# Turning the attention probability tiles of the window and long-range branches with 32×32 vector transposes and SBUF-to-SBUF DMA moves, with a new schedule for their parts and products

A Trainium2 kernel in Tile, reviewed for correctness before it was run.

## The reference

~~~python
import jax, jax.numpy as jnp
from jax import lax
import numpy as np
D_MODEL = 1024
BATCH = 1
SEQ = 1024
DEPTH = 1
MEM_LEN = 256
HEAD_DIM = 64
NSA_HEADS = 8
NSA_GROUPS = 2
NSA_HPG = NSA_HEADS // NSA_GROUPS
NSA_WIDTH = NSA_HEADS * HEAD_DIM
KV_WIDTH = NSA_GROUPS * HEAD_DIM
CMP_BLOCK = 32
CMP_STRIDE = 16
CMP_HIDDEN = 256
SLC_BLOCK = 64
SLC_TOPK = 16
WINDOW = 512
NSA_Q_BLOCK = 64
FORCE = 1e6
CONV_WIDTH = 512
CONV_KSIZE = 31
MEM_HEADS = 4
MEM_HEAD_DIM = 128
MEM_WIDTH = MEM_HEADS * MEM_HEAD_DIM
N_BRANCH = 3
D_FF = -(-8 * D_MODEL // (3 * 256)) * 256
IN_COLS = NSA_WIDTH + 6 * KV_WIDTH + 3 * NSA_HEADS + 2 * CONV_WIDTH + MEM_WIDTH + N_BRANCH * D_MODEL
RMS_EPS = 1e-6
LN_EPS = 1e-5
kernel_name = "nsa_conformer_memxattn_gated_hybrid"
def rms_norm(x, g):
    xf = x.astype(jnp.float32)
    y = xf * lax.rsqrt(jnp.mean(xf * xf, axis=-1, keepdims=True) + RMS_EPS)
    return (y * g.astype(jnp.float32)).astype(x.dtype)
def layer_norm(x, g, b):
    xf = x.astype(jnp.float32)
    mu = jnp.mean(xf, axis=-1, keepdims=True)
    var = jnp.mean(jnp.square(xf - mu), axis=-1, keepdims=True)
    y = (xf - mu) * lax.rsqrt(var + LN_EPS) * g.astype(jnp.float32) + b.astype(jnp.float32)
    return y.astype(x.dtype)
def masked_softmax(s, mask):
    s = jnp.where(mask, s.astype(jnp.float32), -jnp.inf)
    m = jnp.max(s, axis=-1, keepdims=True)
    m = jnp.where(jnp.isfinite(m), m, 0.0)
    e = jnp.exp(s - m)
    den = jnp.sum(e, axis=-1, keepdims=True)
    return e / jnp.where(den > 0, den, 1.0)
def compress_blocks(kv, pos, w1, w2):
    b, g, s, dh = kv.shape
    chunks = kv.reshape(b, g, s // CMP_STRIDE, CMP_STRIDE, dh)
    blocks = jnp.concatenate([chunks[:, :, :-1], chunks[:, :, 1:]], axis=3)
    blocks = (blocks + pos).reshape(b, g, blocks.shape[2], CMP_BLOCK * dh)
    return jax.nn.gelu(blocks @ w1) @ w2
def nsa_attention(q, kc, vc, ks, vs, kw, vw, gate):
    b, g, hpg, s, dh = q.shape
    n_c = kc.shape[2]
    n_sel = ks.shape[2]
    topk = min(SLC_TOPK, n_sel)
    ratio = SLC_BLOCK // CMP_STRIDE
    scale = dh ** -0.5
    qb_len = NSA_Q_BLOCK
    cmp_end = jnp.arange(n_c) * CMP_STRIDE + CMP_BLOCK - 1
    sel_ids = jnp.arange(n_sel)
    bi = jnp.arange(b)[:, None, None, None]
    gi = jnp.arange(g)[None, :, None, None]
    def block(qb):
        q0 = qb * qb_len
        t = q0 + jnp.arange(qb_len)
        qq = lax.dynamic_slice_in_dim(q, q0, qb_len, axis=3) * scale
        gg = lax.dynamic_slice_in_dim(gate, q0, qb_len, axis=3)
        s_c = jnp.einsum('bghqd,bgcd->bghqc', qq, kc)
        p_c = masked_softmax(s_c, cmp_end[None, :] <= t[:, None])
        o_c = jnp.einsum('bghqc,bgcd->bghqd', p_c.astype(vc.dtype), vc)
        imp = jnp.sum(p_c, axis=2)
        imp = jnp.pad(imp, ((0, 0), (0, 0), (0, 0), (1, ratio * (n_sel + 1) - n_c - 1)))
        rows = imp.reshape(b, g, qb_len, n_sel + 1, ratio)
        imp_s = jnp.sum(rows[..., :-1, :], axis=-1) + rows[..., 1:, 0]
        cur = t // SLC_BLOCK
        forced = (sel_ids[None, :] == 0) | (sel_ids[None, :] == cur[:, None]) | (sel_ids[None, :] == cur[:, None] - 1)
        future = sel_ids[None, :] * SLC_BLOCK > t[:, None]
        imp_s = jnp.where(forced, FORCE, jnp.where(future, -FORCE, imp_s))
        _, idx = lax.top_k(imp_s, topk)
        k_g = ks[bi, gi, idx]
        v_g = vs[bi, gi, idx]
        tok = idx[..., None] * SLC_BLOCK + jnp.arange(SLC_BLOCK)
        s_s = jnp.einsum('bghqd,bgqkld->bghqkl', qq, k_g).reshape(b, g, hpg, qb_len, topk * SLC_BLOCK)
        m_s = (tok <= t[:, None, None]).reshape(b, g, 1, qb_len, topk * SLC_BLOCK)
        p_s = masked_softmax(s_s, m_s).reshape(b, g, hpg, qb_len, topk, SLC_BLOCK)
        o_s = jnp.einsum('bghqkl,bgqkld->bghqd', p_s.astype(v_g.dtype), v_g)
        kwb = lax.dynamic_slice_in_dim(kw, q0, WINDOW + qb_len, axis=2)
        vwb = lax.dynamic_slice_in_dim(vw, q0, WINDOW + qb_len, axis=2)
        pos = q0 - WINDOW + jnp.arange(WINDOW + qb_len)
        diff = t[:, None] - pos[None, :]
        m_w = (diff >= 0) & (diff < WINDOW) & (pos[None, :] >= 0)
        s_w = jnp.einsum('bghqd,bgkd->bghqk', qq, kwb)
        p_w = masked_softmax(s_w, m_w)
        o_w = jnp.einsum('bghqk,bgkd->bghqd', p_w.astype(vwb.dtype), vwb)
        return gg[..., 0:1] * o_c + gg[..., 1:2] * o_s + gg[..., 2:3] * o_w
    out = lax.map(block, jnp.arange(s // qb_len))
    out = jnp.transpose(out, (1, 0, 4, 2, 3, 5))
    return out.reshape(b, s, g * hpg * dh)
def hybrid_layer(x, mem, norm_mix, w_in, nsa_qk_norm, cmp_pos, cmp_w1, cmp_w2, w_nsa_out,
                 conv_w, conv_b, conv_ln_g, conv_ln_b, w_conv_out, norm_mem, w_mem_kv,
                 mem_qk_norm, w_mem_out, w_out, norm_ffn, w_gate, w_up, w_down):
    b, s, _ = x.shape
    xn = rms_norm(x, norm_mix)
    proj = xn @ w_in
    sizes = [NSA_WIDTH, 6 * KV_WIDTH, 3 * NSA_HEADS, 2 * CONV_WIDTH, MEM_WIDTH, N_BRANCH * D_MODEL]
    points = [int(p) for p in np.cumsum(sizes)[:-1]]
    q_nsa, kv_nsa, g_nsa, conv_in, q_mem, g_merge = jnp.split(proj, points, axis=-1)
    def heads(t_, n):
        return jnp.transpose(t_.reshape(b, s, n, HEAD_DIM), (0, 2, 1, 3))
    q = rms_norm(heads(q_nsa, NSA_HEADS), nsa_qk_norm[0]).reshape(b, NSA_GROUPS, NSA_HPG, s, HEAD_DIM)
    k_c, v_c, k_s, v_s, k_w, v_w = [heads(t_, NSA_GROUPS) for t_ in jnp.split(kv_nsa, 6, axis=-1)]
    kc = rms_norm(compress_blocks(k_c, cmp_pos[0], cmp_w1[0], cmp_w2[0]), nsa_qk_norm[1])
    vc = compress_blocks(v_c, cmp_pos[1], cmp_w1[1], cmp_w2[1])
    n_sel = s // SLC_BLOCK
    ks = rms_norm(k_s, nsa_qk_norm[2]).reshape(b, NSA_GROUPS, n_sel, SLC_BLOCK, HEAD_DIM)
    vs = v_s.reshape(b, NSA_GROUPS, n_sel, SLC_BLOCK, HEAD_DIM)
    pad = ((0, 0), (0, 0), (WINDOW, 0), (0, 0))
    kw = jnp.pad(rms_norm(k_w, nsa_qk_norm[3]), pad)
    vw = jnp.pad(v_w, pad)
    gate = jnp.transpose(jax.nn.sigmoid(g_nsa).reshape(b, s, NSA_GROUPS, NSA_HPG, 3), (0, 2, 3, 1, 4))
    o_nsa = nsa_attention(q, kc, vc, ks, vs, kw, vw, gate)
    br_nsa = o_nsa @ w_nsa_out
    a, ag = jnp.split(conv_in, 2, axis=-1)
    u = a * jax.nn.sigmoid(ag)
    u = jnp.pad(u, ((0, 0), (CONV_KSIZE - 1, 0), (0, 0)))
    u = lax.conv_general_dilated(u, conv_w, (1,), 'VALID', dimension_numbers=('NWC', 'WIO', 'NWC'),
                                 feature_group_count=CONV_WIDTH) + conv_b
    u = jax.nn.silu(layer_norm(u, conv_ln_g, conv_ln_b))
    br_conv = u @ w_conv_out
    qm = rms_norm(q_mem.reshape(b, s, MEM_HEADS, MEM_HEAD_DIM), mem_qk_norm[0])
    kvm = rms_norm(mem, norm_mem) @ w_mem_kv
    km, vm = jnp.split(kvm, 2, axis=-1)
    km = rms_norm(km.reshape(b, -1, MEM_HEADS, MEM_HEAD_DIM), mem_qk_norm[1])
    vm = vm.reshape(b, -1, MEM_HEADS, MEM_HEAD_DIM)
    s_m = jnp.einsum('bshd,bmhd->bhsm', qm, km).astype(jnp.float32) * (MEM_HEAD_DIM ** -0.5)
    p_m = jax.nn.softmax(s_m, axis=-1)
    o_m = jnp.einsum('bhsm,bmhd->bshd', p_m.astype(vm.dtype), vm).reshape(b, s, MEM_WIDTH)
    br_mem = o_m @ w_mem_out
    gm = jax.nn.sigmoid(g_merge).reshape(b, s, N_BRANCH, D_MODEL)
    merged = gm[:, :, 0] * br_nsa + gm[:, :, 1] * br_conv + gm[:, :, 2] * br_mem
    h = x + merged @ w_out
    hn = rms_norm(h, norm_ffn)
    return h + (jax.nn.silu(hn @ w_gate) * (hn @ w_up)) @ w_down
def setup_inputs(seed: int = 0) -> dict:
    key = jax.random.key(seed)
    k = jax.random.split(key, 24)
    f32 = jnp.float32
    L = DEPTH
    def nrm(kk, shape, fan_in):
        return jax.random.normal(kk, shape, f32) * (fan_in ** -0.5)
    def gain(kk, shape):
        return 1.0 + 0.02 * jax.random.normal(kk, shape, f32)
    def small(kk, shape):
        return 0.01 * jax.random.normal(kk, shape, f32)
    return {
        "x": jax.random.normal(k[0], (BATCH, SEQ, D_MODEL), f32),
        "mem": jax.random.normal(k[1], (BATCH, MEM_LEN, D_MODEL), f32),
        "norm_mix": gain(k[2], (L, D_MODEL)),
        "w_in": nrm(k[3], (L, D_MODEL, IN_COLS), D_MODEL),
        "nsa_qk_norm": gain(k[4], (L, 4, HEAD_DIM)),
        "cmp_pos": 2.0 * small(k[5], (L, 2, CMP_BLOCK, HEAD_DIM)),
        "cmp_w1": nrm(k[6], (L, 2, CMP_BLOCK * HEAD_DIM, CMP_HIDDEN), CMP_BLOCK * HEAD_DIM),
        "cmp_w2": nrm(k[7], (L, 2, CMP_HIDDEN, HEAD_DIM), CMP_HIDDEN),
        "w_nsa_out": nrm(k[8], (L, NSA_WIDTH, D_MODEL), NSA_WIDTH),
        "conv_w": nrm(k[9], (L, CONV_KSIZE, 1, CONV_WIDTH), CONV_KSIZE),
        "conv_b": small(k[10], (L, CONV_WIDTH)),
        "conv_ln_g": gain(k[11], (L, CONV_WIDTH)),
        "conv_ln_b": small(k[12], (L, CONV_WIDTH)),
        "w_conv_out": nrm(k[13], (L, CONV_WIDTH, D_MODEL), CONV_WIDTH),
        "norm_mem": gain(k[14], (L, D_MODEL)),
        "w_mem_kv": nrm(k[15], (L, D_MODEL, 2 * MEM_WIDTH), D_MODEL),
        "mem_qk_norm": gain(k[16], (L, 2, MEM_HEAD_DIM)),
        "w_mem_out": nrm(k[17], (L, MEM_WIDTH, D_MODEL), MEM_WIDTH),
        "w_out": nrm(k[18], (L, D_MODEL, D_MODEL), D_MODEL),
        "norm_ffn": gain(k[19], (L, D_MODEL)),
        "w_gate": nrm(k[20], (L, D_MODEL, D_FF), D_MODEL),
        "w_up": nrm(k[21], (L, D_MODEL, D_FF), D_MODEL),
        "w_down": nrm(k[22], (L, D_FF, D_MODEL), D_FF),
    }
def reference(x, mem, norm_mix, w_in, nsa_qk_norm, cmp_pos, cmp_w1, cmp_w2, w_nsa_out,
              conv_w, conv_b, conv_ln_g, conv_ln_b, w_conv_out, norm_mem, w_mem_kv,
              mem_qk_norm, w_mem_out, w_out, norm_ffn, w_gate, w_up, w_down):
    h = x
    for l in range(DEPTH):
        h = hybrid_layer(h, mem, norm_mix[l], w_in[l], nsa_qk_norm[l], cmp_pos[l], cmp_w1[l], cmp_w2[l],
                         w_nsa_out[l], conv_w[l], conv_b[l], conv_ln_g[l], conv_ln_b[l], w_conv_out[l],
                         norm_mem[l], w_mem_kv[l], mem_qk_norm[l], w_mem_out[l], w_out[l], norm_ffn[l],
                         w_gate[l], w_up[l], w_down[l])
    return h
_drawn_inputs = setup_inputs
def setup_inputs(seed=0):
    import zlib
    import numpy as np
    out = dict(_drawn_inputs(seed))
    spreads = {}
    factors = {'norm_mix': 6.408,
     'nsa_qk_norm': 8.0,
     'cmp_pos': 31.723,
     'conv_b': 39.999,
     'conv_ln_g': 32.906,
     'conv_ln_b': 182.206,
     'norm_mem': 8.0,
     'mem_qk_norm': 8.0,
     'norm_ffn': 14.336}
    for name, (base, spread) in spreads.items():
        noise = np.random.default_rng([zlib.crc32(name.encode()), seed]).standard_normal(out[name].shape)
        drawn = base * np.exp(spread * noise) if base else spread * noise
        out[name] = __import__('jax').numpy.asarray(drawn.astype(out[name].dtype))
    for name, factor in factors.items():
        out[name] = (out[name] * factor).astype(out[name].dtype)
    return out
~~~

## The kernel before

This version passed the check below.

Parts that the change does not touch are left out, as marked.

~~~python
from contextlib import ExitStack
import concourse.bass as bass
import concourse.tile as tile
from concourse import mybir
from concourse.masks import make_identity
from concourse._compat import with_exitstack
F32 = mybir.dt.float32
F32R = mybir.dt.float32r
BF16 = mybir.dt.bfloat16
AF = mybir.ActivationFunctionType
OP = mybir.AluOpType
AX = mybir.AxisListType
PSUM = bass.MemoryType.PSUM
DRAM = bass.MemoryType.DRAM
P = 128
S = 1024
D = 1024
NT = S // P
KT = D // P
FF = 2816
MEM = 256
NEG = -1.0e30
BIG = 3.0e38
RMS_EPS = 1e-6
LN_EPS = 1e-5
C_Q, C_KC, C_VC, C_KV, C_G, C_A, C_AG, C_QM, C_GM = 0, 512, 640, 768, 1280, 1304, 1816, 2328, 2840
TAPS = 31
FILL, TAP = 2000000, 1000000
ORDER = mybir.DependencyInfo(mybir.DependencyClass.NoSync, mybir.DependencyReason.DATA)
N_EARLY = 12
WB, SPREAD = 6, 84
TAP_LEAD = 12
N_MAIN, N_W, N_F = 16, 3, 2
# ... lines 34 to 38 left out
):
# ... lines 40 to 43 left out
    cp = ctx.enter_context(tc.tile_pool(name="consts", bufs=1))
    slabs = ctx.enter_context(tc.tile_pool(name="slabs", bufs=N_MAIN))
    wsp = ctx.enter_context(tc.tile_pool(name="wsp", bufs=N_W))
    wfp = ctx.enter_context(tc.tile_pool(name="wfp", bufs=N_F))
    stage = ctx.enter_context(tc.tile_pool(name="stage", bufs=2))
    t4p = ctx.enter_context(tc.tile_pool(name="t4p", bufs=4))
    t2p = ctx.enter_context(tc.tile_pool(name="t2p", bufs=6))
    fstp = ctx.enter_context(tc.tile_pool(name="fstp", bufs=1))
    fzp = ctx.enter_context(tc.tile_pool(name="fzp", bufs=2))
    smp = ctx.enter_context(tc.tile_pool(name="smp", bufs=12))
    cnt = [3, 2, 2]
    psp = [ctx.enter_context(tc.tile_pool(name=f"psp{i}", bufs=c, space=PSUM)) for i, c in enumerate(cnt)]
    pfp = ctx.enter_context(tc.tile_pool(name="pfp", bufs=8 - sum(cnt), space=PSUM))
    drp = ctx.enter_context(tc.tile_pool(name="drp", bufs=1, space=DRAM))
# ... lines 58 to 61 left out
    def slab(shape, dt=F32R):
        return slabs.tile([P] + shape, dt, tag="slab", name=nm("slab"))
    def wslab(shape, dt=F32R):
        return wsp.tile([P] + shape, dt, tag="wsl", name=nm("wsl"))
    def fslab(shape, dt=F32R):
        return wfp.tile([P] + shape, dt, tag="fsl", name=nm("fsl"))
# ... lines 68 to 71 left out
    def t4(shape, dt=F32):
        return t4p.tile([P] + shape, dt, tag="t4", name=nm("t4"))
    def t2(shape, dt=F32, p=P):
        return t2p.tile([p] + shape, dt, tag="t2", name=nm("t2"))
    def small(n):
        if n > 8:
            return smp.tile([P, n], F32, tag="smw", name=nm("smw"), bufs=3)
        return smp.tile([P, n], F32, tag="sm", name=nm("sm"))
    order = [i for j in range(max(cnt)) for i, c in enumerate(cnt) if j < c]
    def bank(shape, dt=F32, p=P, at=None):
# ... lines 82 to 84 left out
        return psp[at].tile([p] + shape, dt, tag=f"ps{at}", name=nm("ps"))
    def fbank(shape, dt=F32, p=P):
        return pfp.tile([p] + shape, dt, tag="pf", name=nm("pf"))
# ... lines 88 to 91 left out
    def const(shape, dt, name, p=P):
        return cp.tile([p] + shape, dt, tag=name, name=name)
# ... lines 94 to 101 left out
    def sub(eng, o, a, b):
        eng.tensor_tensor(o, a, b, op=OP.subtract)
    def split(hi, lo, src, eng=None):
        m = nc.scalar.copy(hi, src)
        return m, (eng or nc.vector).tensor_tensor(lo, src, hi.bitcast(F32), op=OP.subtract)
# ... lines 107 to 113 left out
    products = []
    def mm(o, a, b, start, stop):
        m = nc.tensor.matmul(o, a, b, start=start, stop=stop)
        n = 1
# ... lines 118 to 161 left out
    pd = drp.tile([2, 4, 2, 4, 32, 4, P], F32, tag="pd", name="pd")
    zd = drp.tile([3, KT, P, S], F32, tag="zd", name="zd")
    ud = drp.tile([4, P, S], F32, tag="ud", name="ud")
    od = drp.tile([4, P, S], F32, tag="od", name="od")
    md = drp.tile([4, P, 2, S], F32, tag="md", name="md")
    qraw = drp.tile([2, NT, P, 512], F32, tag="qraw", name="qraw")
    qt_m = drp.tile([NT, 4, 32, 4, P], F32, tag="qt_m", name="qt_m")
    qt_n = drp.tile([NT, 2, 2, 32, 4, P], F32, tag="qt_n", name="qt_n")
    gcol = const([2 * KT], F32, "gcol")
    def follow(m, i, why):
        tc.add_manual_dep(m.ins, i.name, ORDER, reason=why)
# ... lines 173 to 180 left out
    def turn_pair(src, g0, dests, after=None):
        for kp in range(4):
# ... lines 183 to 187 left out
            for kk in range(2):
                los.append(nc.vector.scalar_tensor_tensor(lo[:, kk], b[:, kk], g[kk], hi[:, kk].bitcast(F32),
                                                          op0=OP.mult, op1=OP.subtract).ins)
    def turned_pair(js, kp, after=None, at=None):
        b = bank([2, 256], at=at)
        for kk in range(2):
# ... lines 194 to 199 left out
    XN = [[None] * 4 for _ in range(2)]
    def xn(hl, k, half, a=0, b=512):
        return XN[half][k // 2][:, hl, k % 2, a:b]
    def rows2(src, r0):
# ... lines 204 to 217 left out
    def unit(src, shape, alloc=wslab, eng=None, load=False, after=None):
        if alloc is fslab:
            st = fstp.tile([P] + shape, F32, tag="fst", name=nm("fst"))
        else:
            st = stage.tile([P] + shape, F32, tag="st", name=nm("st"))
# ... lines 223 to 229 left out
        return (w, ld.ins) if load else w
    def col_unit(w, c0, n=P, alloc=wslab, eng=None, load=False):
        return unit(w[:, c0:c0 + n].rearrange("(k p) c -> p k c", p=P), [w.shape[0] // P, n], alloc, eng,
                    load)
    def row_units(w, c0, alloc=wslab, eng=None):
        return [unit(w[u * 512:(u + 1) * 512, c0:c0 + 256].rearrange("(k p) c -> p k c", p=P), [4, 256], alloc, eng)
                for u in range(2)]
# ... lines 237 to 253 left out
    def wide_unit(w, c0, u, alloc=wslab, eng=None):
        st = stage.tile([P, 2, 512], F32, tag="st", name=nm("st"))
# ... lines 256 to 387 left out
    tw = drp.tile([4, 2, P, 2, 512], F32, tag="tw", name="tw")
# ... lines 389 to 408 left out
    for ct in range(4):
# ... lines 410 to 423 left out
        if ct == 3:
            st = stage.tile([P, KT, 24], F32, tag="st", name=nm("st"))
# ... lines 426 to 445 left out
    def compress_in(kind, c0):
# ... lines 447 to 456 left out
        AB = slab([2, 8, 2, 64], F32)
        A, B = AB[:, 0], AB[:, 1]
# ... lines 459 to 509 left out
    MN = [slab([2, 4, 256]) for _ in range(2)]
    turn_pair(xs, KT, lambda kp: tuple(MN[kp // 2][:, hl, 2 * (kp % 2):2 * (kp % 2) + 2, :] for hl in range(2)))
    def mn(hl, k, half, a, b):
        return MN[k // 4][:, hl, k % 4, a:b]
    KM = slab([2, 4, 256])
    VM = slab([2, 2, 512])
# ... lines 516 to 538 left out
    def mem_queries(raw):
        QM = t4([2, 2, 2, 4, 32], F32R)
# ... lines 541 to 567 left out
    def mem_squares(hp, tp, pm):
        T_ = t4([2, 4, 2, 2, 32])
        for tt in range(2):
            nc.vector.transpose(T_[:, :, :, :, tt, :].rearrange("p m c h s -> p h (m c) s"),
                                pm[:, tt].rearrange("p h (b s) -> p h b s", s=32))
        for a in range(4):
            stored.append(nc.sync.dma_start(pd[hp, tp, :, :, :, a, :].rearrange("m c r x -> r (m c) x"),
                                            T_[32 * a:32 * a + 32].rearrange("p m c h t s -> p (m c) (h t s)")).ins)
    def mem_load(hp, tp):
        PT = slab([2, 2, 4, 2, 2, 32])
# ... lines 578 to 580 left out
    def mem_out(hp, tp, PT, after=None, products_after=None):
        follow(nc.scalar.copy(PT[:, 0], PT[:, 1].bitcast(F32)), after or exps[-1],
               "parts behind the next unit's exponentials")
        for mb in range(2):
            part = nc.gpsimd.tensor_tensor(PT[:, 1, mb], PT[:, 1, mb].bitcast(F32), PT[:, 0, mb].bitcast(F32),
                                           op=OP.subtract)
        o = bank([2, 256])
        for hl, h, mb in [(hl, h, mb) for hl in range(2) for h in range(2) for mb in range(2)]:
            hh = 2 * hp + h
            ov = o[:, h, :].rearrange("p (t a s) -> p t a s", t=2, a=4)
            p_ = PT[:, hl, mb, :, h].rearrange("p a t s -> p t a s")
            m = mm(ov, VM[:, 0, mb, hh * P:(hh + 1) * P], p_, (hl, h, mb) == (0, 0, 0), (hl, h, mb) == (1, 1, 1))
            if products_after is not None and (hl, h, mb) == (0, 0, 0):
                follow(m, products_after, "values behind a later tile's products")
            if hl == 0:
                mm(ov, VM[:, 1, mb, hh * P:(hh + 1) * P], p_, False, False)
        om = [PT[:, hl, 0].rearrange("p a h t s -> p (a h t s)").rearrange("p (h t) -> p h t", h=2) for hl in range(2)]
        split(om[0], om[1], o)
        for hl in range(2):
            follow(nc.sync.dma_start(
                md[2 * hp:2 * hp + 2, :, hl, tp * 256:(tp + 1) * 256].rearrange("h p t -> p h t"),
                om[hl].bitcast(F32)), stored[-1], "outputs behind the squares")
        return part.ins
    def mem_attention(ws):
        raws, PT = [mem_qload(0), mem_qload(1)], {}
        QM = mem_queries(raws.pop(0))
        for u in range(8):
# ... lines 608 to 610 left out
            if u < 7:
                QM = mem_queries(raws.pop(0))
            mem_squares(u // 4, u % 4, pm)
            queries(ws, u, 1, rqn)
            if u > 1:
                part = mem_out(0 if u < 6 else 1, (u - 2) % 4, PT[u - 2])
            if u > 0:
                PT[u - 1] = mem_load((u - 1) // 4, (u - 1) % 4)
            if u == 3:
                stat_rms(rqn[:, 0:4])
            if u > 3:
                square_queries(1, u - 4, rqn, part)
        return [PT[6], mem_load(1, 3)]
    ws = [wide_unit(w_in, C_Q, u, alloc=slab if u == 3 else wslab) for u in range(4)]
    rest = mem_attention(ws)
    stat_rms(rqn[:, 4:8], exps[-1])
    KSW = [slab([2, S]) for _ in range(2)]
    nc.vector.tensor_copy(KSW[0][:, :, 0:64], klast[:, :, 0:64].bitcast(F32))
    def key_cols(s, t):
        if s == 1:
            return KSW[1][:, :, t * P:(t + 1) * P]
        return klast if t == NT - 1 else KSW[0][:, :, 64 + t * P:64 + (t + 1) * P]
    VSW = [slab([NT, 2, P]) for _ in range(2)]
    ws = [wide_unit(w_in, C_KV, u, alloc=t4 if u == 3 else wslab) for u in range(4)]
    def keys(t, cat, after=None):
        b = bank([2, 2, P], F32R)
        for j in range(4):
            m = nc.tensor.transpose(b[:, j // 2, j % 2, :], cat[:, j].rearrange("p a d -> p (a d)"), identr)
            if after is not None:
                follow(m, after, "turned behind half of a later tile's products")
        for s in range(2):
            nc.vector.tensor_copy(key_cols(s, t), b[:, s].bitcast(F32))
    def fetch(t):
        r = t4([2, 512])
        return square_fetch(1, t, (r[:, 0], r[:, 1]))
    cats, fetched, kept = [], [fetch(4), fetch(5)], []
    for t in range(NT):
        v = wide_proj(ws, t).rearrange("p (s a g d) -> p s a g d", s=2, a=2, g=2)
        half = products[-12][0]
        if t == 1:
            mem_out(1, 2, rest.pop(0))
        elif t == 4:
            mem_out(1, 3, rest.pop(0), kept[1], products[-1][0])
        kn = t2([2, 2, 64])
        vh, vl = ([VSW[s][:, t, :, 64 * l:64 * l + 64] for s in range(2)] for l in range(2))
        def highs():
            for s in range(2):
# ... lines 658 to 663 left out
        cat = t2([4, 2, 64], F32R)
        split(cat[:, :, 0, :], cat[:, :, 1, :], kn.rearrange("p s g d -> p (s g) d"))
        cats.append((t, cat))
        if t < 4:
            square_queries(1, 4 + t, rqn, bufs=fetched.pop(0), turned=normed.ins)
            if t < 2:
                fetched.append(fetch(6 + t))
        if t > 2:
            keys(*cats.pop(0), half)
    for c in cats:
        keys(*c)
    with low(TAP):
        along = products[first_tap:]
        total, run, j = sum(n for _, n in along), 0, 0
        for m, n in along:
            while j < len(taps) and run * (len(taps) + TAP_LEAD) >= j * total:
                tc.add_manual_dep(tap(*taps[j]).ins, m.name, ORDER, reason="taps along the projections")
                j += 1
            run += n
    for ct in range(4):
        nc.sync.dma_start(ud[ct], U[ct][:, 1])
    def balanced(n):
        return [n] if n <= 4 else [n - n // 2, n // 2]
    def softmax_tail(i, g, br, h0, rec, tiles):
        for h in range(2):
            c0 = (4 * g + h0 + h) * 3 + br
            nc.gpsimd.tensor_scalar(tiles[h], tiles[h], rec[:, h:h + 1], gsb[:, i, c0:c0 + 1], op0=OP.mult, op1=OP.mult)
    QS, OB, QN, PC, SPT, WT, WP, WF = {}, {}, {}, {}, {}, {}, {}, {}
    anchors, behind, tails, value_lows = [], [], [], []
    squares, mem_in, wcasts = [], [], []
    wd = drp.tile([2 * NT, 20, 32, 4, P], F32, tag="wd", name="wd")
    def chunks(i, br):
        if br == 2:
            k0, out = max(0, i - 4), []
            for n in balanced(i + 1 - k0):
                out.append((KSW[1], k0 * P, 0, n))
                k0 += n
            return out
        front = i + 1 if i < 3 else (2 if i < 5 else 3)
        out, at = [(KSW[0], 0, 64, front)], front
        while at < min(i + 1, NT - 1):
            n = min(i + 1, NT - 1) - at
            out.append((KSW[0], 64 + at * P, 0, n))
            at += n
        if i == NT - 1:
            out.append((klast, 0, 0, 1))
        return out
    def load_q(i, g):
        QN[(i, g)] = t2([4, 4, 32])
        for u in range(2):
            nc.sync.dma_start(QN[(i, g)][64 * u:64 * u + 64].rearrange("p a h s -> p (a h s)"),
                              qt_n[i, g].rearrange("c r a x -> (c r) (a x)"))
    def turn_q(i, g):
        QT = stage.tile([P, 2, 4, 4, 32], F32R, tag="st", name=nm("qt"))
        split(QT[:, 0], QT[:, 1], QN[(i, g)].rearrange("p a h s -> p h a s"), nc.gpsimd)
        QS[(i, g)] = QT.rearrange("p l h a s -> p l h (a s)")
    def scores(i, g, br, hp):
        if br == 1 and hp == 0:
            PC[(i, g)] = t2([2, 2 * P])
        QT = QS[(i, g)]
        nb = i + 1 - (0 if br == 1 else max(0, i - 4))
        if br == 1:
            short = [PC[(i, g)][:, 0, h * 64:(h + 1) * 64] for h in range(4)]
            pt = slab([2, S], F32)
            tiles = [pt[:, h, :nb * P] for h in range(2)]
        else:
            pt = wslab([2 * S], F32)
            tiles = [pt[:, h * nb * P:(h + 1) * nb * P] for h in range(2)]
        mn_, den, rec = small(8), small(4), small(4)
        parts = chunks(i, br)
        for h in range(2):
            hh = 2 * hp + h
            o, last = 0, None
            for ci, (K, c0, lead, n) in enumerate(parts):
                w = lead + n * P
                b = bank([512], at=0)[:, :w]
                mm(b, QT[:, 0, hh, :], K[:, g, c0:c0 + w], True, False)
                mm(b, QT[:, 1, hh, :], K[:, g, c0:c0 + w], False, True)
                if lead:
                    a_ = mn_[:, 6 + h:7 + h]
                    nc.vector.tensor_tensor_reduce(short[hh], b[:, :lead], cmask[:, i, :], op0=OP.add, op1=OP.min,
                                                   scale=-0.125, scalar=BIG, accum_out=a_)
                    nc.scalar.activation(short[hh], short[hh], AF.Exp, scale=-1.0, bias=a_,
                                         accum_out=den[:, 2 + h:3 + h])
                if ci == len(parts) - 1:
                    m = strip[:, 768 - n * P:]
                elif br == 2:
                    m = strip[:, :n * P]
                else:
                    m = strip[:, P:(n + 1) * P]
                acc = mn_[:, 3 * h + ci:3 * h + ci + 1]
                peak = nc.vector.tensor_tensor_reduce(
                    tiles[h][:, o:o + n * P], b[:, lead:], m, op0=OP.add, op1=OP.min, scale=-0.125,
                    scalar=BIG if last is None else last, accum_out=acc)
                last = acc
                o += n * P
            exps.append(nc.scalar.activation(tiles[h], tiles[h], AF.Exp, scale=-1.0, bias=last,
                                             accum_out=den[:, h:h + 1]).ins)
            if h == 0 and tails:
                tails.pop()(peak.ins)
        todo = list(behind)
        behind.clear()
        for f_ in todo:
            f_(peak.ins)
        def tail(after):
            n = 4 if br == 1 else 2
            follow(nc.vector.reciprocal(rec[:, :n], den[:, :n]), after, "reciprocals behind the next maxima")
            if br == 1:
                if i == 0:
                    nc.vector.tensor_scalar(rec[:, 2:4], rec[:, 2:4], rowok, None, op0=OP.mult)
                softmax_tail(i, g, 0, 2 * hp, rec[:, 2:4], short[2 * hp:2 * hp + 2])
            softmax_tail(i, g, br, 2 * hp, rec[:, 0:2], tiles)
            if br == 2:
                behind.append(lambda after: turn_window(i, g, hp, nb, pt, after))
            elif hp == 1 and (i, g) != (NT - 1, 1):
                behind.append(lambda after: turn_short(i, g, after))
        tails.append(tail)
        return tiles
    def turn_window(i, g, hp, nb, pt, after):
        full = min(nb, 4)
        if hp == 0:
            WT[(i, g)] = [(wslab([16, 4, 32], F32)[:, :4 * full], 0, full)]
            if nb > 4:
                t5 = pt[:, 2 * nb * P:2 * nb * P + 512].rearrange("p (n h q) -> p n h q", h=4, q=32)
                WT[(i, g)].append((t5, 4, 1))
        both = pt[:, :2 * nb * P].rearrange("p (h n k) -> p n h k", h=2, k=32)
        for T_, j0, n in WT[(i, g)]:
            follow(nc.vector.transpose(T_[:, :, 2 * hp:2 * hp + 2, :], both[:, 4 * j0:4 * (j0 + n)]), after,
                   "turned behind the next maxima")
        if hp == 1:
            behind.append(lambda after: square_store(i, g, after))
    def turn_short(i, g, after):
        pc = PC[(i, g)]
        T_ = pc[:, 1].rearrange("p (n h q) -> p n h q", n=2, h=4)
        follow(nc.vector.transpose(T_, pc[:, 0].rearrange("p (h n k) -> p n h k", h=4, k=32)), after,
               "turned behind the next maxima")
        PC[(i, g)] = w = t2([4, 4, 32], p=64)
        for a in range(4):
            for n in range(2):
                nc.sync.dma_start(w[32 * n:32 * n + 32, a].rearrange("k h q -> k (h q)"),
                                  T_[32 * a:32 * a + 32, n].rearrange("k h q -> k (h q)"))
    def square_store(i, g, after):
        for T_, j0, n in WT[(i, g)]:
            for a in range(4):
                st = nc.sync.dma_start(
                    wd[2 * i + g, 4 * j0:4 * (j0 + n), :, a, :].rearrange("n k q -> k n q"),
                    T_[32 * a:32 * a + 32].rearrange("p n h q -> p n (h q)"))
                follow(st, after, "stores behind the next maxima")
                squares.append(st.ins)
    def window_load(i, g):
        full = min(i + 1, 4)
        WT[(i, g)] = slab([4, 4, 4, 32])
        for j0 in range(0, full, 2):
            square_load(WT[(i, g)][:, j0:min(j0 + 2, full)], i, g, j0)
    def square_load(o, i, g, j0):
        n = o.shape[1]
        squares.append(nc.sync.dma_start(
            o.bitcast(F32).rearrange("p j a h q -> p j (a h q)"),
            wd[2 * i + g, 4 * j0:4 * (j0 + n)].rearrange("(j b) k a q -> (b k) j (a q)", b=4)).ins)
    def window_parts(i, g, j0):
        nb = min(i + 1, 5)
        if j0 >= nb:
            return
        if j0 == 0 and nb > 4:
            WF[(i, g)] = t4([2, 4, 4, 32], F32R)
            square_load(WF[(i, g)][:, 0:1], i, g, 4)
        n = min(2, nb - j0)
        if j0 == 4:
            lo, hi = WF[(i, g)][:, 0:1], WF[(i, g)][:, 1:2]
        else:
            lo, hi = WT[(i, g)][:, j0:j0 + n], t4([2, 4, 4, 32], F32R)[:, :n]
        m, _ = split(hi, lo, lo.bitcast(F32), nc.gpsimd)
        follow(m, exps[-1], "parts behind the last exponential")
        wcasts.append(m.ins)
        WP[(i, g, j0)] = (hi, lo)
    def window_products(i, g, j0):
        nb, k0 = min(i + 1, 5), max(0, i - 4)
        if j0 >= nb:
            return
        o = OB[(i, g)].rearrange("p h (a q) -> p h a q", a=4)
        for j in range(min(2, nb - j0)):
            for hl, t_ in enumerate(WP[(i, g, j0)]):
                m = mm(o, VSW[1][:, k0 + j0 + j, g, :], t_[:, j].rearrange("p a h q -> p h a q"),
                       False, j0 + j == nb - 1 and hl == 1)
        if j0 < 4:
            anchors.append((WB + nb, m.ins))
    def heads_out(i, g):
        o = OB[(i, g)]
        bot = t2([4, P], p=64)
        nc.scalar.copy(bot, o[64:128])
        nc.vector.tensor_tensor(bot, o[0:64], bot, op=OP.add)
        put = lambda: follow(
            nc.sync.dma_start(od[2 * g:2 * g + 2, :, i * P:(i + 1) * P].rearrange("c (h d) t -> d (c h) t", d=64), bot),
            exps[-1], "stored behind the last exponential")
        due.setdefault(4 * (2 * i + g) + 10, []).insert(0, put)
    def short_parts(i, g):
        OB[(i, g)] = bank([4, P], at=2)
        SPT[(i, g)] = t2([4, 4, 32], F32R)
        turned = PC[(i, g)]
        if (i, g) == (NT - 1, 1):
            b = bank([4, P], at=1)[:64]
            for h in range(4):
                nc.tensor.transpose(b[:, h, :], PC[(i, g)][:, 0, h * 64:(h + 1) * 64], ident)
            turned = b.rearrange("p h (a q) -> p a h q", a=4)
        split(SPT[(i, g)][:64], SPT[(i, g)][64:], turned)
    def short_product(i, g):
        m = mm(OB[(i, g)].rearrange("p h (a q) -> p h a q", a=4), vcmp[:, g, :],
               SPT[(i, g)].rearrange("p a h q -> p h a q"), True, False)
        anchors.append((3, m.ins))
    def values(u, tiles):
        i, g, br, hp = u
        o = OB[(i, g)]
        nb = i + 1
        oh = o[:, 2 * hp:2 * hp + 2, :].rearrange("p h q -> p (h q)")
        for j0 in range(0, nb, 2):
            js = range(j0, min(j0 + 2, nb))
            b = bank([2, 2, P], at=1)
            pt = t4([2, 2, 2 * P], F32R)
            for j in js:
                for h in range(2):
                    nc.tensor.transpose(b[:, j - j0, h, :], tiles[h][:, j * P:(j + 1) * P], ident)
            n = len(js)
            bv = b.rearrange("p j h q -> p j (h q)")
            _, part = split(pt[:, 0, :n], pt[:, 1, :n], bv[:, :n])
            for j in js:
                for hl in range(2):
                    m = mm(oh, VSW[0][:, j, g, :], pt[:, hl, j - j0, :], False, False)
            value_lows.append(part.ins)
        anchors.append((WB + nb, m.ins))
    load_q(0, 0)
    turn_q(0, 0)
    due = {}
    for n in range(2 * NT):
        i, g = n // 2, n % 2
        for at, br, hp in ((0, 2, 0), (1, 2, 1), (2, 1, 0), (3, 1, 1)):
            step = 4 * n + at
            for f_ in due.pop(step, []):
                f_()
            if (br, hp) == (2, 0) and n + 1 < 2 * NT:
                load_q((n + 1) // 2, (n + 1) % 2)
            if (br, hp) == (1, 0) and n + 1 < 2 * NT:
                turn_q((n + 1) // 2, (n + 1) % 2)
            if step in (4 * (2 * NT - 1), 4 * (2 * NT - 1) + 2):
                for k in range(len(mem_in), len(mem_in) + 2):
                    mem_in.append(slab([2, S]))
                    follow(nc.sync.dma_start(mem_in[k].bitcast(F32), md[k]), squares[-1], "behind the squares")
            tiles = scores(i, g, br, hp)
            if br == 2 and hp == 0:
                for late, what, j0 in ((7, window_parts, 0), (8, window_parts, 2), (8, window_products, 0),
                                       (9, window_parts, 4), (9, window_products, 2), (9, window_products, 4)):
                    due.setdefault(step + late, []).append(lambda f=what, i=i, g=g, j0=j0: f(i, g, j0))
                due[step + 9].append(lambda i=i, g=g: heads_out(i, g))
            if br == 2:
                continue
            if hp == 0:
                due.setdefault(step + 4, []).append(lambda i=i, g=g: window_load(i, g))
                if n < 2 * NT - 1:
                    due[step + 4].append(lambda i=i, g=g: short_parts(i, g))
                else:
                    due[step + 3].insert(-1, lambda i=i, g=g: short_parts(i, g))
                due[step + 4].append(lambda i=i, g=g: short_product(i, g))
            due.setdefault(step + 4, []).append(lambda u=(i, g, br, hp), tiles=tiles: values(u, tiles))
    tails.pop()(exps[-1])
    while due:
        for f_ in due.pop(min(due)):
            f_()
    late = (3 * KT - N_EARLY) * 2 * KT
    total = sum(w_ for w_, _ in anchors)
    spread, run = [], 0
    for w_, ins in anchors:
        run += w_
        while len(spread) < min(late, late * run * 100 // (total * SPREAD)):
            spread.append(ins)
    with low(FILL):
# ... lines 938 to 940 left out
        for n_, h_ in halves:
            b_, d_ = (2, 0, 1)[n_ // KT], n_ % KT
            if h_ == 0:
                ws[n_] = col_unit(w_in, C_GM + b_ * D + d_ * P, alloc=fslab,
                                  eng=nc.vector if n_ < N_EARLY else nc.gpsimd)
            w = ws[n_]
            ps = fbank([512])
            for k in range(KT):
                first = mm3(ps, w[:, 0, k, :], w[:, 1, k, :], xn(0, k, h_), xn(1, k, h_), k == 0, k == KT - 1)
                if n_ >= N_EARLY:
                    at = min(j + 2, late - 1) if k == 0 else j
                    tc.add_manual_dep(first.ins, spread[at].name, ORDER, reason="spread over the attention")
                    j += 1
            z = fzp.tile([P, 512], F32, tag="fz", name=nm("fz"))
            with low(-2 * FILL):
                nc.scalar.copy(z, ps)
            nc.scalar.dma_start(zd[b_, d_, :, h_ * 512:(h_ + 1) * 512], z)
    def layer_norm(units):
        U = [slab([2, S], F32) for _ in range(4)]
        for ct in range(4):
            follow(nc.sync.dma_start(U[ct][:, 1], ud[ct]), squares[-1], "behind the last squares")
        def sum4(part):
            for a, b_ in ((0, 1), (2, 3), (0, 2)):
                i0 = U[a][:, part] if (a, b_) != (0, 2) else U[0][:, 0]
                i1 = U[b_][:, part] if (a, b_) != (0, 2) else U[2][:, 0]
                m = nc.vector.tensor_tensor(U[a][:, 0], i0, i1, op=OP.add)
                if part:
                    follow(m, value_lows[-1], "sums behind the last values' parts")
                yield
        halves = [slice(half * 512, (half + 1) * 512) for half in range(2)]
        yield from sum4(1)
        for c in halves:
            yield
            pm_ = bank([512])
            after = products[-1][0]
            follow(mm(pm_, ones, U[0][:, 0, c], True, True), after, "means behind the last products")
            for ct in range(4):
                nc.vector.tensor_tensor(U[ct][:, 1, c], U[ct][:, 1, c], pm_, op=OP.subtract)
# ... lines 979 to 983 left out
        for c in halves:
            yield
            turn[1] += c is halves[1]
            pv = bank([512], at=0 if c is halves[1] else None)
            after = products[-1][0]
            follow(mm(pv, ones, U[0][:, 0, c], True, True), after, "means behind the last products")
            rs = t2([512])
            nc.scalar.activation(rs, pv, AF.Sqrt, scale=1.0, bias=LN_EPS)
# ... lines 992 to 997 left out
        for ct in range(4):
            nc.scalar.activation(U[ct][:, 0], U[ct][:, 1], AF.Silu, scale=cw[:, ct, 32:33], bias=cw[:, ct, 33:34])
            w = slab([2, S])
            split(w[:, 0], w[:, 1], U[ct][:, 0])
            units.append(w)
            yield
    def heads_in(k):
        w = slab([2, S])
        raw = w[:, 1].bitcast(F32)
        nc.sync.dma_start(raw, od[k])
        split(w[:, 0], w[:, 1], raw)
        return w
    def alt(dp, th):
        return acc[dp].rearrange("p d (q h c) -> p d h q c", q=2, h=2)[:, :, th]
    acc = [slab([2, S], F32) for _ in range(4)]
    MG = [[None] * 4 for _ in range(2)]
# ... lines 1014 to 1016 left out
    for n_, (br, wt) in enumerate(branches):
        ins = nxt
        for dp in range(4):
            w = unit(wt[0, :, dp * 256:(dp + 1) * 256].rearrange("(k p) c -> p k c", p=P), [4, 256],
                     alloc=anyslab if n_ else fslab if dp < 2 else wslab,
                     after=None if n_ or dp == 0 else exps[-1] if dp == 1 else wcasts[-4 if dp == 2 else -3])
            if dp == 2 and n_ == 0:
                tc.add_manual_dep(wcasts[-3], casts[-1].name, ORDER, reason="last parts behind a weight tile's cast")
                nxt = [heads_in(k) for k in range(4)]
            elif n_ == 1:
                nxt = conv
            for d_ in (2 * dp, 2 * dp + 1):
                for _ in range(2 if n_ else (1, 1, 1, 1, 2, 2, 3, 3)[d_]):
                    next(steps, None)
                wc = (d_ % 2) * P
                zz = t4([S])
                nc.sync.dma_start(zz, zd[br, d_])
                follow(nc.scalar.activation(zz, zz, AF.Sigmoid), exps[-1], "behind the last exponential")
                for half in range(2):
                    z = zz[:, half * 512:(half + 1) * 512]
                    if n_ == 0 and dp < 2:
                        turn[2 if half else 1] += 1
                        ps = fbank([512]) if d_ % 2 and half else bank([512], at=0)
                    else:
                        ps = (anybank if n_ or dp < 2 and half else bank)([512])
                    for k in range(4):
                        i_ = ins[k]
# ... lines 1044 to 1050 left out
                    else:
                        nc.vector.tensor_tensor(z, ps, z, op=OP.mult)
                        nc.gpsimd.tensor_tensor(a, a, z, op=OP.add)
                for th in range(0 if n_ < 2 else 2 if dp > 1 else 1):
                    if d_ % 2 == 0:
# ... lines 1056 to 1059 left out
    hd = drp.tile([4, P, 2, D], F32, tag="hd", name="hd")
    FH = FF // P // 2
    ad = drp.tile([FF // P, P, S], F32, tag="ad", name="ad")
    ads = drp.tile([4, FH, P, 512], F32, tag="ads", name="ads")
# ... lines 1064 to 1082 left out
    T = [[None] * 2 for _ in range(4)]
    raw, held, last = [None, None], [[], []], []
    def sb_fz():
        return fzp.tile([P, 2, 256], F32, tag="fz", name=nm("fz"))
# ... lines 1087 to 1098 left out
    def norm_h(tp, at=(None, None)):
# ... lines 1100 to 1109 left out
        def keep(n, j, v, c=c):
# ... lines 1111 to 1113 left out
            if last:
                for pair_ in last:
                    for m, behind in zip(two, pair_):
                        tc.add_manual_dep(m.ins, behind.ins.name, ORDER, reason="sums' parts behind the rows'")
# ... lines 1118 to 1151 left out
    gff = fstp.tile([P, D], F32, tag="fst", name="gff")
    nc.sync.dma_start(gff, norm_ffn.to_broadcast([P, D]))
    sq2 = [small(2) for _ in range(NT)]
    H = [slab([2, D], F32) for _ in range(4)]
# ... lines 1156 to 1167 left out
    def sum_out(i, eng=None):
        return out_operand([tw[i, u] for u in range(2)], eng)
    def acc_sum(o, a_, b_, op):
        for i in range(2):
            oo, aa, bb = (alt(v[0] + i, v[1]) for v in (o, a_, b_))
# ... lines 1173 to 1183 left out
    es = drp.tile([2, P, 2, 4, P], F32, tag="es", name="es")
# ... lines 1185 to 1199 left out
    X = [bank([512], at=0) for _ in range(3)] + [fbank([512])]
    Y = [bank([512], at=1 + j // 2) for j in range(4)]
# ... lines 1202 to 1274 left out
    def pieces(f):
        st = []
        for w in (w_gate, w_up):
            r = stage.tile([P, 2, 4, P], F32, tag="st", name=nm("st"))
# ... lines 1279 to 1283 left out
        if f % 2 == 0:
            A, S12, S34 = (wslab([2, 2, 4, P]) for _ in range(3))
            U = fstp.tile([P, 2, 4, P], F32R, tag="fst", name=nm("u2"))
            U = (U[:, 0], U[:, 1])
        else:
            A, S12, S34 = (al([2, 2, 4, P]) for al in (fslab, fslab, slab))
            U = tuple(fzp.tile([P, 4, P], F32R, tag="fz", name=nm("u2")) for _ in range(2))
# ... lines 1291 to 1309 left out
    def seven(f, A, S12, S34, U):
# ... lines 1311 to 1314 left out
        def ts(n_):
            return lambda hl, k: T[n_][k // 2][:, hl, k % 2, :]
        def plus(o, a_, b_):
            nc.vector.tensor_tensor(o, a_, b_, op=OP.add)
        p1, c11, u4, c22, c21 = (t2([512]) for _ in range(5))
# ... lines 1320 to 1343 left out
    X, Y = [[fbank([512]) if i is None else bank([512], at=i) for i in at] for at in pools]
    H = [slab([2, D], F32) for _ in range(4)]
    def ch(k):
        return chain[k // 2][:, k % 2]
    def src2():
# ... lines 1349 to 1351 left out
        return stage.tile([P, 2, 512], F32, tag="st", name=nm("st"))
# ... lines 1353 to 1387 left out
    def p4(k):
        c = pair(src2(), aq(k, 1, 1), wq(k, 1, 0))
        sub(nc.vector, c[:, 1], c[:, 1], ch(k)[:, 1])
        return c
    def product(B, srcs, start, last=False):
        def operand(k):
            s_ = srcs(k)
# ... lines 1395 to 1435 left out
_INS = ["x", "mem", "norm_mix", "w_in", "nsa_qk_norm", "cmp_pos", "cmp_w1", "cmp_w2", "w_nsa_out", "conv_w", "conv_b",
        "conv_ln_g", "conv_ln_b", "w_conv_out", "norm_mem", "w_mem_kv", "mem_qk_norm", "w_mem_out", "w_out",
        "norm_ffn", "w_gate", "w_up", "w_down"]
_OUTS = [((1, 1024, 1024), "float32")]
def kernel(**inputs):
# ... lines 1441 to 1447 left out
    for name in _INS:
        a = _np.ascontiguousarray(inputs[name])
        arrays[f"in_{name}_dram"] = a
        args.append(nc.dram_tensor(f"in_{name}_dram", a.shape, _mybir.dt.from_np(a.dtype), kind="ExternalInput").ap())
    for i, (shape, dtype) in enumerate(_OUTS):
        dt = _mybir.dt.from_np(_np.dtype(dtype))
        args.append(nc.dram_tensor(f"out_{i}_dram", shape, dt, kind="ExternalOutput").ap())
# ... lines 1455 to 1459 left out
~~~

## The change

The window branch used to regroup its 32×32-transposed blocks through the DRAM scratch `wd`, and the long-range branch turned its tiles with TensorE transposes through PSUM. The change sends both branches down one path. The Vector engine transposes 32×32 blocks, sixteen small DMAs per turned tile move them within SBUF to their final partitions, and common `tile_parts` and `tile_products` functions split and multiply them. This removes the DRAM round trip and frees TensorE and one PSUM pool from the transposes. Only the last head group keeps the TensorE path, because nothing follows it to hide the DMA latency.

~~~diff
--- before.py
+++ after.py
@@ -687,9 +687,9 @@
     def softmax_tail(i, g, br, h0, rec, tiles):
         for h in range(2):
             c0 = (4 * g + h0 + h) * 3 + br
             nc.gpsimd.tensor_scalar(tiles[h], tiles[h], rec[:, h:h + 1], gsb[:, i, c0:c0 + 1], op0=OP.mult, op1=OP.mult)
-    QS, OB, QN, PC, SPT, WT, WP, WF = {}, {}, {}, {}, {}, {}, {}, {}
+    QS, OB, QN, PC, SPT, WT, WP, WF, WO = {}, {}, {}, {}, {}, {}, {}, {}, {}
     anchors, behind, tails, value_lows = [], [], [], []
     squares, mem_in, wcasts = [], [], []
     wd = drp.tile([2 * NT, 20, 32, 4, P], F32, tag="wd", name="wd")
     def chunks(i, br):
@@ -723,13 +723,10 @@
         QT = QS[(i, g)]
         nb = i + 1 - (0 if br == 1 else max(0, i - 4))
         if br == 1:
             short = [PC[(i, g)][:, 0, h * 64:(h + 1) * 64] for h in range(4)]
-            pt = slab([2, S], F32)
-            tiles = [pt[:, h, :nb * P] for h in range(2)]
-        else:
-            pt = wslab([2 * S], F32)
-            tiles = [pt[:, h * nb * P:(h + 1) * nb * P] for h in range(2)]
+        flat = (slab if br == 1 else wslab)([2 * S], F32)
+        tiles = [flat[:, h * nb * P:(h + 1) * nb * P] for h in range(2)]
         mn_, den, rec = small(8), small(4), small(4)
         parts = chunks(i, br)
         for h in range(2):
             hh = 2 * hp + h
@@ -772,27 +769,49 @@
                 if i == 0:
                     nc.vector.tensor_scalar(rec[:, 2:4], rec[:, 2:4], rowok, None, op0=OP.mult)
                 softmax_tail(i, g, 0, 2 * hp, rec[:, 2:4], short[2 * hp:2 * hp + 2])
             softmax_tail(i, g, br, 2 * hp, rec[:, 0:2], tiles)
-            if br == 2:
-                behind.append(lambda after: turn_window(i, g, hp, nb, pt, after))
-            elif hp == 1 and (i, g) != (NT - 1, 1):
-                behind.append(lambda after: turn_short(i, g, after))
+            if moved_squares(i, g, br):
+                if br == 1 and hp == 1:
+                    behind.append(lambda after: turn_short(i, g, after))
+                behind.append(lambda after: turn_tiles(i, g, br, hp, nb, flat, after))
         tails.append(tail)
         return tiles
-    def turn_window(i, g, hp, nb, pt, after):
-        full = min(nb, 4)
+    def moved_squares(i, g, br):
+        return br == 2 or (i, g) != (NT - 1, 1)
+    def turn_tiles(i, g, br, hp, nb, pt, after):
+        key = (i, g, br)
         if hp == 0:
-            WT[(i, g)] = [(wslab([16, 4, 32], F32)[:, :4 * full], 0, full)]
-            if nb > 4:
-                t5 = pt[:, 2 * nb * P:2 * nb * P + 512].rearrange("p (n h q) -> p n h q", h=4, q=32)
-                WT[(i, g)].append((t5, 4, 1))
+            full = min(nb, 4)
+            if br == 2:
+                WT[key] = [(wslab([16, 4, 32], F32)[:, :4 * full], 0, full)]
+                if nb > 4:
+                    t5 = pt[:, 2 * nb * P:2 * nb * P + 512].rearrange("p (n h q) -> p n h q", h=4, q=32)
+                    WT[key].append((t5, 4, 1))
+            else:
+                WT[key] = [(slab([16, 4, 32], F32)[:, :4 * min(4, nb - j0)], j0, min(4, nb - j0))
+                           for j0 in range(0, nb, 4)]
         both = pt[:, :2 * nb * P].rearrange("p (h n k) -> p n h k", h=2, k=32)
-        for T_, j0, n in WT[(i, g)]:
+        for T_, j0, n in WT[key]:
             follow(nc.vector.transpose(T_[:, :, 2 * hp:2 * hp + 2, :], both[:, 4 * j0:4 * (j0 + n)]), after,
                    "turned behind the next maxima")
         if hp == 1:
-            behind.append(lambda after: square_store(i, g, after))
+            behind.append(lambda after: move_squares(key, after))
+    def move_squares(key, after):
+        for T_, j0, n in WT.pop(key):
+            if key[2] == 2 and j0:
+                WF[key] = t4([2, 4, 4, 32], F32R)
+                o = WF[key][:, 0:1]
+            else:
+                o = slab([4, 4, 4, 32])[:, :n]
+            WO[(key, j0)] = o
+            for a in range(4):
+                for b in range(4):
+                    st = nc.sync.dma_start(
+                        o.bitcast(F32)[32 * b:32 * b + 32, :, a].rearrange("k j h q -> k j (h q)"),
+                        T_[32 * a:32 * a + 32].rearrange("k (j b) h q -> k j b (h q)", b=4)[:, :, b])
+                    follow(st, after, "moved behind the next maxima")
+                    squares.append(st.ins)
     def turn_short(i, g, after):
         pc = PC[(i, g)]
         T_ = pc[:, 1].rearrange("p (n h q) -> p n h q", n=2, h=4)
         follow(nc.vector.transpose(T_, pc[:, 0].rearrange("p (h n k) -> p n h k", h=4, k=32)), after,
@@ -801,52 +820,38 @@
         for a in range(4):
             for n in range(2):
                 nc.sync.dma_start(w[32 * n:32 * n + 32, a].rearrange("k h q -> k (h q)"),
                                   T_[32 * a:32 * a + 32, n].rearrange("k h q -> k (h q)"))
-    def square_store(i, g, after):
-        for T_, j0, n in WT[(i, g)]:
-            for a in range(4):
-                st = nc.sync.dma_start(
-                    wd[2 * i + g, 4 * j0:4 * (j0 + n), :, a, :].rearrange("n k q -> k n q"),
-                    T_[32 * a:32 * a + 32].rearrange("p n h q -> p n (h q)"))
-                follow(st, after, "stores behind the next maxima")
-                squares.append(st.ins)
-    def window_load(i, g):
-        full = min(i + 1, 4)
-        WT[(i, g)] = slab([4, 4, 4, 32])
-        for j0 in range(0, full, 2):
-            square_load(WT[(i, g)][:, j0:min(j0 + 2, full)], i, g, j0)
-    def square_load(o, i, g, j0):
-        n = o.shape[1]
-        squares.append(nc.sync.dma_start(
-            o.bitcast(F32).rearrange("p j a h q -> p j (a h q)"),
-            wd[2 * i + g, 4 * j0:4 * (j0 + n)].rearrange("(j b) k a q -> (b k) j (a q)", b=4)).ins)
-    def window_parts(i, g, j0):
-        nb = min(i + 1, 5)
+    def tile_parts(i, g, br, j0):
+        nb = min(i + 1, 5) if br == 2 else i + 1
         if j0 >= nb:
             return
-        if j0 == 0 and nb > 4:
-            WF[(i, g)] = t4([2, 4, 4, 32], F32R)
-            square_load(WF[(i, g)][:, 0:1], i, g, 4)
+        key = (i, g, br)
         n = min(2, nb - j0)
-        if j0 == 4:
-            lo, hi = WF[(i, g)][:, 0:1], WF[(i, g)][:, 1:2]
+        if br == 2 and j0 == 4:
+            lo, hi = WF[key][:, 0:1], WF[key][:, 1:2]
         else:
-            lo, hi = WT[(i, g)][:, j0:j0 + n], t4([2, 4, 4, 32], F32R)[:, :n]
-        m, _ = split(hi, lo, lo.bitcast(F32), nc.gpsimd)
+            at = j0 % 4
+            lo, hi = WO[(key, j0 - at)][:, at:at + n], t4([2, 4, 4, 32], F32R)[:, :n]
+        m, part = split(hi, lo, lo.bitcast(F32), nc.gpsimd if br == 2 else nc.vector)
         follow(m, exps[-1], "parts behind the last exponential")
-        wcasts.append(m.ins)
-        WP[(i, g, j0)] = (hi, lo)
-    def window_products(i, g, j0):
-        nb, k0 = min(i + 1, 5), max(0, i - 4)
+        if br == 2:
+            wcasts.append(m.ins)
+        else:
+            value_lows.append(part.ins)
+        WP[(key, j0)] = (hi, lo)
+    def tile_products(i, g, br, j0):
+        nb, k0 = (min(i + 1, 5), max(0, i - 4)) if br == 2 else (i + 1, 0)
         if j0 >= nb:
             return
         o = OB[(i, g)].rearrange("p h (a q) -> p h a q", a=4)
         for j in range(min(2, nb - j0)):
-            for hl, t_ in enumerate(WP[(i, g, j0)]):
-                m = mm(o, VSW[1][:, k0 + j0 + j, g, :], t_[:, j].rearrange("p a h q -> p h a q"),
-                       False, j0 + j == nb - 1 and hl == 1)
-        if j0 < 4:
+            for hl, t_ in enumerate(WP[((i, g, br), j0)]):
+                m = mm(o, VSW[br - 1][:, k0 + j0 + j, g, :], t_[:, j].rearrange("p a h q -> p h a q"),
+                       False, br == 2 and j0 + j == nb - 1 and hl == 1)
+        if br == 1:
+            anchors.append((2 * WB + 2 * nb, m.ins) if j0 + 2 >= nb else (0, m.ins))
+        elif j0 < 4:
             anchors.append((WB + nb, m.ins))
     def heads_out(i, g):
         o = OB[(i, g)]
         bot = t2([4, P], p=64)
@@ -907,23 +912,27 @@
                 for k in range(len(mem_in), len(mem_in) + 2):
                     mem_in.append(slab([2, S]))
                     follow(nc.sync.dma_start(mem_in[k].bitcast(F32), md[k]), squares[-1], "behind the squares")
             tiles = scores(i, g, br, hp)
+            def later(late, f, *args):
+                due.setdefault(step + late, []).append(lambda: f(*args))
             if br == 2 and hp == 0:
-                for late, what, j0 in ((7, window_parts, 0), (8, window_parts, 2), (8, window_products, 0),
-                                       (9, window_parts, 4), (9, window_products, 2), (9, window_products, 4)):
-                    due.setdefault(step + late, []).append(lambda f=what, i=i, g=g, j0=j0: f(i, g, j0))
-                due[step + 9].append(lambda i=i, g=g: heads_out(i, g))
-            if br == 2:
-                continue
-            if hp == 0:
-                due.setdefault(step + 4, []).append(lambda i=i, g=g: window_load(i, g))
                 if n < 2 * NT - 1:
-                    due[step + 4].append(lambda i=i, g=g: short_parts(i, g))
+                    later(6, short_parts, i, g)
                 else:
-                    due[step + 3].insert(-1, lambda i=i, g=g: short_parts(i, g))
-                due[step + 4].append(lambda i=i, g=g: short_product(i, g))
-            due.setdefault(step + 4, []).append(lambda u=(i, g, br, hp), tiles=tiles: values(u, tiles))
+                    later(5, short_parts, i, g)
+                for late, f_, b_, j0 in ((6, tile_parts, 1, 0), (7, tile_parts, 1, 2), (7, tile_products, 1, 0),
+                                         (7, tile_parts, 2, 0), (8, tile_parts, 1, 4), (8, tile_products, 1, 2),
+                                         (8, tile_parts, 2, 2), (8, tile_parts, 1, 6), (8, tile_products, 1, 4),
+                                         (8, tile_products, 2, 0), (9, tile_parts, 2, 4), (9, tile_products, 1, 6),
+                                         (9, tile_products, 2, 2), (9, tile_products, 2, 4)):
+                    if moved_squares(i, g, b_):
+                        later(late, f_, i, g, b_, j0)
+                    if (late, f_) == (6, tile_parts):
+                        later(6, short_product, i, g)
+                later(9, heads_out, i, g)
+            if br == 1 and not moved_squares(i, g, br):
+                later(4, values, (i, g, br, hp), tiles)
     tails.pop()(exps[-1])
     while due:
         for f_ in due.pop(min(due)):
             f_()
~~~

## The check

The check is the build for the chip, then a run in the instruction-level simulator with its race detector on. The run must end, and the outputs must be finite and agree with the reference within bounds. The ways it can end:

A. it passes
B. a data race: two accesses to the same memory (SBUF, PSUM or DRAM) that nothing orders, a PSUM bank conflict among them
C. a semaphore race: a wait that different increments can meet, or an increment or clear that is not ordered with a wait and can change what the wait sees
D. deadlock or hang: instructions wait on each other for ever, whether the build finds the cycle, the simulator stops, or the run times out
E. NaN or inf turns up in an output or on the way
F. wrong values: finite, but they differ from the reference by more than the check allows
G. a read of memory that was never written or still holds another tile's data, or an access out of bounds
H. the build refuses the kernel: no space, an operand or instruction that the hardware rules do not allow, or a check of the builder such as low-precision accumulation
I. the chip stops the program with an error

## The review, before the run

**Slab slots (least trusted).** `slabs` has `N_MAIN` = 16 slots and the change leaves that number alone.

Several slabs stay live through the attention:
- `KSW` takes 2 and `VSW` takes 2.
- `XN` has 2×4 tiles of [2, 2, 512] fp32, 8 KiB each. Their allocation is not shown, but 64 KiB fits in no other pool.
- The gate fillers read all of `XN`. They are tied to `spread`, which ends at 84% of the anchor weight, about the end of i = 6.

That leaves 4 slots for most of the attention. The old code rotated two score slabs and one window slab through them.

The new slab users in code order, for head group n = 2i+g, are:
- Step 4n+2: `flat` of br 1, hp 0 (A0).
- Step 4n+3, inside `scores`: `flat` of br 1, hp 1 (A1).
- Step 4n+3, at the end: `todo` is [`move_squares(n,2)`, `turn_tiles(n,1,0)`]. The first writes the window destination `slab([4, 4, 4, 32])` (O2). The second writes `slab([16, 4, 32], F32)` once per four blocks, so T1a, and T1b as well when nb > 4.
- Step 4n+5: `move_squares(n,1)` writes O1a and O1b.

For i ≤ 3 this needs A0, A1, O2 and T1a, exactly four. The previous group's O1a and O2 can be freed in time, because their parts follow exponentials of steps 4n+1, 4n+2 and 4n+3 only.

At i = 4 (n = 8, nb = 5) T1b becomes a fifth. At its first write, none of the other four can be released:
- A0 is still read by the very transpose that writes T1b (`both[:, 4 * j0:4 * (j0 + n)]` with j0 = 4).
- A1 is read by the hp 1 transposes, which write both T1a and T1b.
- T1a is released only by the moves into O1a. O1a is first written after T1b in slab order, and the moves also wait for the hp 1 transposes.
- O2 is released by `tile_products(2,2)`. Its `tile_parts(2,0)` at step 4n+7 carries `follow(m, exps[-1], ...)`, the exponential of step 4n+6. That exponential works in A0 of group n+1, which comes after T1b, O1a and O1b in slab order.

Reordering other ready work does not help, because each release depends on T1b. The fillers cannot free `XN` either: their later matmuls depend on anchors of groups that come after this point. The scheduler should therefore find no progress at n = 8.

**t4 slots.** There are four. WF(n), the high parts and WF(n+1) overlap, but `tile_products(1,0)`, `(1,2)` and `(1,4)` each free a tile before the next is required. No cycle was found.

**wsl slots.** Two score tiles and one turned tile use three of three, as before. The fifth window block sits at 1280..1791 of 2048 elements, which is in bounds.

**Layouts.** In T_, partition 32a+k of block 4j+b goes to partition 32b+k at `[j, a, h, q]`. That matches the old DRAM mapping `(b k) j (a q)`. Source and destination both have shape [32, n, 128], and partitions appear only in dim 0. Safe.

**Uninitialised reads.** For nb not a multiple of 4, `[:, :n]` limits moves, parts and products to written blocks. Safe.

**PSUM accumulation.** `short_product` starts the bank at step 4n+6, before any `tile_products`. The window's last product carries stop. For the last group, `values` is appended after `short_product` at step 66. Safe.

**Ordering and closures.** Tile tracks the moves, the in-place low parts and the reads. `later` binds its arguments at the call. Safe.

**Numerics.** The same high/low split is used. Safe.

Chances: A 9%, B 1%, C 1%, D 82%, E 0.5%, F 2%, G 1.5%, H 2.5%, I 0.5%.

Forecast: D

## The result

The version deadlocked.

~~~text
DeadlockException: Deadlock detected!
Tile slab_816_4809 (needed by I-4811, InstStreamTranspose from kernel.py::795) is waiting for a slot of tag 'slab' of pool 'slabs' (bufs=16); all of that tag's slots are held by slab_23_193, slab_24_194, slab_25_195, slab_26_196, slab_382_2681, slab_383_2682, slab_384_2684, slab_385_2685, slab_62_400, slab_63_401, slab_64_402, slab_65_403, slab_795_4702, slab_805_4743, slab_813_4774, slab_815_4808.
Tile ps_852_4971 (needed by I-4972, InstMatmult from kernel.py::116) is waiting for a slot of tag 'ps0' of pool 'psp0' (bufs=3); all of that tag's slots are held by ps_849_4951, ps_850_4957, ps_851_4965.
Tile qt_894_5197 (needed by I-5198, InstTensorCopy from kernel.py::105) is waiting for a slot of tag 'st' of pool 'stage' (bufs=2); all of that tag's slots are held by qt_793_4698, qt_843_4943.
Tile fst_1329_8019 (needed by I-8020, InstDMACopy from kernel.py::223) is waiting for a slot of tag 'fst' of pool 'fstp' (bufs=1); all of that tag's slots are held by fst_1323_7958.
Tile fsl_1324_7960 (needed by I-7961, InstTensorCopy from kernel.py::105) is waiting for a slot of tag 'fsl' of pool 'wfp' (bufs=2); all of that tag's slots are held by fsl_1312_7838, fsl_1318_7899.
If the tiles on a line above must be live at the same time, raise bufs= for their tag or give some of them another tag.
  line 1464, in kernel: with _tile.TileContext(nc, schedule_with_timeline_sim=True) as tc:
~~~

## Why

The fault is a shortage of `slab` slots. In the new `turn_tiles`, the branch `WT[key] = [(slab([16, 4, 32], F32)...` takes one slab per four blocks. `move_squares` takes as many again as destinations. `N_MAIN` stays at 16.

**Where it stops.** Line 795 counts out to the `nc.vector.transpose` in `turn_tiles`. The waiter `slab_816_4809` directly follows the held `slab_815_4808`, and the transposes follow as 4810 and 4811. So 815 is the first turned tile and 816 the second, which exists only for nb > 4.

Between `slab_813_4774` and 4808 lie 33 numbers. That is sixteen moves, one more tile, and sixteen moves, which is the window's `move_squares` with its fifth block. So 813 is the window destination. The long-range score tiles of hp 0 and hp 1 count out to 795 and 805.

**Which group.** From `qt_793` to `qt_843` the code allocates 50 tiles, and from there to `qt_894` it allocates 51. The extra one is the t4 of `tile_parts(1, 4)` for the preceding group, taken only when that group has nb > 4. So the stuck group has nb > 4 and its predecessor does not: n = 8, i = 4, g = 0.

**Who holds the other twelve.** `slab_382`, `383`, `384` and `385` fit `KSW` and `VSW`, with the one `tensor_copy` at the gap in their numbers. The two runs of four, 23–26 and 62–65, fit `XN`, whose allocation is not shown. Four slots remain for the rotation.

**The cycle.** In code order come 795, 805, 813, 815 and then the waiter 816. After it come this group's two long-range destinations (837 and 838 by count) and the next group's first long-range score tile (845 by count).

- 795 is read by the waiting transpose itself.
- 805 is read by the hp 1 transposes, one of which writes 816.
- 815 is read by moves into the first destination, which comes after 816 in slab order.
- 813 is read by the window's parts and products. `tile_parts(2, 0)` runs at step 39 and carries `follow(m, exps[-1], ...)`, the exponential of step 38. That exponential works in place in 845, which is also after 816.

Every release therefore waits for 816 or for a slab behind it. Groups up to n = 7 need only four and were placed.

The other lines of the message are downstream. By count, `ps_849` to `ps_852` are the next group's long-range score banks, whose readers write 845. `qt_793` holds that group's queries. The `fst` and `fsl` waits fit the gate weights, whose products are tied to the attention by `spread`.

The old code needed three rotating slabs per group, two score tiles and one window load. The long-range turning went through PSUM and `t4`.

**Repair.** None is shown. If SBUF has the room, one more slot would do: `N_MAIN` = 17 (not run). With 816 placed, both score tiles are released by the transposes, and the two destinations can take their slots. The moves then free 815 and 816 for the next group's score tiles. That breaks this cycle rather than hiding it. It costs 8 KiB per partition, because a slab is 2048 fp32 elements. Another tag for the second turned tile would also give 816 a slot (not run).

The evidence does not settle whether SBUF has that room, whether 17 carries the later groups, or whether the values are then right. The addresses of the moves and the arithmetic of the products and of the high/low split have no part in the deadlock; only the reads and the ordering edge named above do.

## On a chip

No harm on a chip: the `DeadlockException` is raised out of the `with _tile.TileContext(...)` line while slots are being assigned, so there is no finished program to run. This rests on the tool message.

## The review in hindsight

The review was right in letter and cause. The deciding step was counting the long-lived slabs (2 + 2 + 8) against `N_MAIN`, then listing the rotating ones in order of first write. That gave "At i = 4 (n = 8, nb = 5) T1b becomes a fifth", with a reason for each of the other four. The message shows that waiter and those four holders, and the tile counts give that group.

The step that closed the case was following `exps[-1]` from `tile_parts(2,0)` to the next group's score slab. Without it the review's list would have had no reason for the window destination. The code holds a second one: the window's products come after the long-range products in the same `OB` bank, and those need 837 and 838. The eight `XN` slots were inferred from hidden lines, and the holders agree with it. The t4 check found no cycle, and the message reports no wait on that tag.

## What to carry to other kernels

When a change moves a turning step from PSUM or DRAM into SBUF tiles of an existing tag, subtract the long-lived tiles from `bufs`. Then list the remaining ones in order of first write at the largest trip size, not the first. For each holder, ask whether its last reader needs the waiting tile or one that comes later in that tag. Follow ordering-only edges too, such as "behind the last exponential": they can tie a release to a tile that has no slot yet.
